# A change to a kernel

A Trainium2 kernel in raw Bass. Each change is traced through the code before it is run; then its result is given, and at the end why.

## The inputs

From the reference program:

~~~python
D_MODEL = 1024
BATCH = 1
SEQ = 256
DEPTH = 2
MEM_LEN = 256
EPS = 1e-6
Q_BLOCK = 128
A_HEADS = 8
A_QK_DIM = 64
A_V_DIM = 2 * A_QK_DIM
A_WIDTH = A_HEADS * A_V_DIM
B_WIDTH = D_MODEL // 2
CONV_W = 3
C_HEADS = 12
C_DIM = 128
C_WIDTH = C_HEADS * C_DIM
X_HEADS = 4
X_DIM = 128
X_WIDTH = X_HEADS * X_DIM
EVEN_MIX = A_WIDTH + B_WIDTH + X_WIDTH
ODD_MIX = C_WIDTH + X_WIDTH
EVEN_IN = 4 * A_WIDTH + 4 * B_WIDTH + 2 * X_WIDTH
ODD_IN = 4 * C_WIDTH + C_HEADS + 2 * X_WIDTH
DEPTH_2 = 1
GRID_W = 64
CTX_LEN = 256
HEAD_DIM = 64
ATTN_HEADS = 8
ATTN_KV_HEADS = 2
GQA_GROUP = ATTN_HEADS // ATTN_KV_HEADS
RET_HEADS = 8
ATTN_WIDTH = ATTN_HEADS * HEAD_DIM
KV_WIDTH = ATTN_KV_HEADS * HEAD_DIM
RET_WIDTH = RET_HEADS * HEAD_DIM
MIX_WIDTH = ATTN_WIDTH + RET_WIDTH
IN_PROJ_WIDTH = ATTN_WIDTH + 2 * KV_WIDTH + 4 * RET_WIDTH
FFN_HIDDEN = -(-8 * D_MODEL // (3 * 256)) * 256
N_MOD = 6
QBLOCK = 128
RET_CHUNK = 128
ROPE_BASE = 10000.0
ATTN_SCALE = HEAD_DIM ** -0.5
def setup_inputs(seed=0):
    out = dict(first_inputs(seed))
    for name, value in second_inputs(seed + 1).items():
        if name != "x":
            out[name + "_2"] = value
    return out
def setup_inputs(seed=0):
    import zlib
    import numpy as np
    out = dict(_drawn_inputs(seed))
    spreads = {}
    factors = {'e_norm_g': 3.112,
     'e_a_q_norm_g': 8.0,
     'e_a_k_norm_g': 8.0,
     'e_a_out_norm_g': 7.789,
     'e_b_conv_b': 8.0,
     'e_x_q_norm_g': 8.0,
     'e_x_k_norm_g': 8.0,
     'e_mem_norm_g': 8.0,
     'o_norm_g': 8.0,
     'o_c_q_norm_g': 8.0,
     'o_c_k_norm_g': 8.0,
     'o_x_q_norm_g': 8.0,
     'o_x_k_norm_g': 8.0,
     'o_mem_norm_g': 8.0,
     'g_post_mix_2': 200.0,
     'g_pre_ffn_2': 86.31,
     'g_post_ffn_2': 190.879,
     'q_norm_g_2': 64.0,
     'k_norm_g_2': 64.0,
     'ctx_2': 3.382,
     'c_ctx_2': 3.86,
     'b_mod_2': 8.0,
     'g_pre_mix_2': 8.0,
     'ret_decay_fwd_2': 8.0,
     'ret_decay_bwd_2': 8.0}
    for name, (base, spread) in spreads.items():
        noise = np.random.default_rng([zlib.crc32(name.encode()), seed]).standard_normal(out[name].shape)
        drawn = base * np.exp(spread * noise) if base else spread * noise
        out[name] = __import__('jax').numpy.asarray(drawn.astype(out[name].dtype))
    for name, factor in factors.items():
        out[name] = (out[name] * factor).astype(out[name].dtype)
    return out
~~~

## The kernel

This version passes the check below. Parts that the changes do not touch are left out, as marked.

~~~python
import math
from contextlib import ExitStack
import numpy as np
import concourse.bass as bass
from concourse import mybir
F32 = mybir.dt.float32
F32R = mybir.dt.float32r
ACT = mybir.ActivationFunctionType
ALU = mybir.AluOpType
AX = mybir.AxisListType
P = 128
D = 1024
T = 256
NT = T // P
KT = D // P
CW = 512
SUBK = 2
RAWK = 4
RAW_SLOTS, SPLIT_SLOTS, LEAD = 3, 4, 3
EPS = 1e-6
LAM_INIT = 0.8 - 0.6 * math.exp(-0.3 * 0)
FFN = 2816
EVEN_Y, ODD_Y, MIX_Y = 2048, 2048, 1024
BIG = -1e30
ROW = dict(e_norm=0, e_mem=8, o_norm=16, o_mem=24, pre_mix=32, pre_ffn=40, b_mod=48, c=96, c_ctx=104,
           conv_w=112, conv_b=124)
ROW2 = dict(aq=0, ak=1, aon=2, exq=3, exk=4, cq=5, ck=6, oxq=7, oxk=8)
CONST = {}
def constants():
# ... lines 30 to 39 left out
    at, out = 0, []
# ... lines 41 to 44 left out
    first = np.concatenate(out, axis=1)
# ... lines 46 to 55 left out
    return first, ret, np.ascontiguousarray(np.concatenate([cc, ss], axis=1))
class Step:
    def __init__(self, kind, panel=None, sub=None, h=None, src=None, dst=None, waits=(), xn=None, ready=None,
                 key=None, scale=None, bias=None, half=None, tile=None, gs=None, c=None, h_evac=None, gate=None,
# ... lines 60 to 66 stand in the diff
        self.tile, self.gs, self.c, self.h_evac, self.gate = tile, gs, c, h_evac, gate
        self.gate_tile, self.tiles, self.prev_s, self.part = gate_tile, tiles, prev_s, part
        self.what, self.after, self.rows, self.chunk, self.u, self.ctx = what, after, rows, chunk, u, ctx
        self.prev, self.mod_read, self.bias_done, self.which, self.mod_sb = prev, mod_read, bias_done, which, mod_sb
# ... lines 71 to 76 stand in the diff
class Sub:
    def __init__(self, i, panel, k0, nk, first, last, waits):
        self.i, self.panel, self.k0, self.nk, self.waits = i, panel, k0, nk, waits
        self.first, self.last = first, last
class Load:
    def __init__(self, i, w, row, nk, col, ncols, read):
        self.i, self.w, self.row, self.nk, self.col, self.ncols, self.read = i, w, row, nk, col, ncols, read
class Head:
    def __init__(self, type, g, j, tile, ready, gain=None, rows=None, part=0, base=0, kT_sb=None):
        self.type, self.g, self.j, self.tile, self.ready = type, g, j, tile, ready
# ... lines 87 to 90 left out
class Plan:
    def __init__(self):
        self.steps = []
        self.count = {}
        self.subs = []
        self.busy = {}
        self.acc_uses = 0
        self.src = {}
# ... lines 99 to 106 left out
    def tick(self, st, *names):
        for n in names:
            self.count[n] = self.count.get(n, 0) + 1
            st.on[n] = self.count[n]
    def step(self, kind, **kw):
        st = Step(kind, **kw)
        self.steps.append(st)
        return st
    def uses(self, st, bank, by):
        st.free[bank] = self.busy.get(bank)
        self.busy[bank] = (by, st.on[by])
    def next_acc(self, st, by):
        st.acc = self.acc_uses % 2
        st.free["acc"] = self.busy.get(("acc", st.acc))
        self.busy[("acc", st.acc)] = (by, st.on[by])
        self.acc_uses += 1
    def panel(self, w, col, ncols, src, evac, orient="tok", kts=KT, opened=False, order=None, put_off=False, **kw):
        pan = Panel(w, col, ncols, src, orient, kts)
        ev = Step("evac_" + evac, panel=pan, **kw)
# ... lines 126 to 132 stand in the diff
                 "mix": ("sq_ready", "sq_ready", "v_evac", "v_evac"), "ffa": ("tanh_ready", "gate_ready"), "ffb": ("ytmp_ready", "yhi_ready", "y_ready")}
        frees = {"norm": "qk_evac", "copy": "v_evac", "gate": "gate_ready", "conv_h": "v_evac", "conv_c": "conv_u",
                 "conv_b": "v_evac", "conv_z": "gate_ready", "resid": "resid_done", "forget": "forget_in",
                 "rope": "rope_done", "normrope": "norm_mid", "ctxkv": "v_evac", "latkv": "v_evac",
                 "mix": "v_evac", "ffa": "gate_ready", "ffb": "ytmp_ready"}
        pan.ev, pan.ticks, pan.frees = ev, ticks[evac], frees[evac]
        pan.acc = self.acc_uses % 2
        pan.free_acc = self.busy.get(("acc", pan.acc))
        self.acc_uses += 1
        pan.done = 0
        pan.put_off = put_off
        if not opened:
            for a, b in order or [(0, kts)]:
                self.parts(pan, a, b)
        return ev
    def parts(self, pan, first, end):
        for k0 in range(first, end, SUBK):
            nk = min(SUBK, end - k0)
            first = pan.done == 0
            pan.done += nk
            waits = []
# ... lines 154 to 160 stand in the diff
            self.subs.append(sub)
            self.steps.append(Step("sub", sub=sub))
            if sub.last:
                ev = pan.ev
                ev.done, ev.acc = len(self.subs), pan.acc
                self.tick(ev, *pan.ticks)
# ... lines 167 to 173 stand in the diff
                    self.put_off.append(ev)
                    if ev.kind == "evac_rope":
                        self.put_off.append(Step("late_half", first=ev))
# ... lines 177 to 188 left out
    def at(self, pos, make, rank=0):
        self.later.setdefault(max(pos, self.pos), []).append((rank, len(self.steps), make))
    def run_due(self, pos):
        for _, _, make in sorted(self.later.pop(pos, []), key=lambda x: x[0]):
            make()
# ... lines 194 to 212 stand in the diff
        self.heads += 1
        self.pending[h.g] = self.pending.get(h.g, 0) + 1
        kind = h.type
# ... lines 216 to 259 left out
        def due(at, make, rank=0):
# ... lines 261 to 327 left out
        for half in range(2):
            self.at(pos, lambda half=half: make(half))
    def residual(self):
        return [(n, self.count[n]) for n in ("resid_done", "post_done") if n in self.count]
    def load(self, what, after=0, rows=0):
        st = self.step("load", what=what, after=after, rows=rows)
        self.tick(st, "loaded_" + what)
        return st
    def mod(self, pos, chunk, ctx=False, gate=False):
# ... lines 337 to 343 left out
        def out():
# ... lines 345 to 348 left out
            st = self.step("mod_out", chunk=chunk, ctx=ctx, gate=gate, mod_read=self.count["mod_read"],
                           bias_done=self.count.get("bias_done", 0))
# ... lines 351 to 357 left out
def make_plan(stop=None):
    pl = Plan()
    def heads(kind, g, evs, base, n, tile0, gap=4, **kw):
        ready = [(s, e.on[s]) for e in evs for s in ("qk_evac", "v_evac") if s in e.on]
        for j in range(n):
            pl.head(Head(kind, g, j, tile0 + j, ready, **kw), base, gap)
# ... lines 364 to 378 stand in the diff
           pl.panel(W, 1536, CW, "x", "norm", gs=64, dst=("g1", 1)),
           pl.panel(W, 2560, CW, "x", "copy", dst=("g1", 2))]
# ... lines 381 to 385 left out
    evs = [pl.panel(W, 6144, CW, "x", "norm", gs=128, dst=("g0", 0)),
           pl.panel("e_w_mem_kv", 0, CW, "side", "norm", gs=128, dst=("g0", 1)),
           pl.panel("e_w_mem_kv", CW, CW, "side", "copy", dst=("g0", 2))]
# ... lines 389 to 395 stand in the diff
    pl.panel(W, 5120, CW, "x", "conv_b", "col")
    ev = pl.panel(W, 5632, CW, "x", "conv_z", "col", tile=8)
    st = pl.step("conv", gate=ev.on["gate_ready"], v_evac=pl.count["v_evac"])
# ... lines 399 to 414 stand in the diff
    pl.panel(W, 6144, 12, "x", "forget")
    pl.step("forget_log")
    def forget_sum():
        st = pl.step("forget_sum")
# ... lines 419 to 424 left out
    for g in range(3):
# ... lines 426 to 432 left out
        if g == 2:
            st = pl.norm_rows("g2", "g2", ("loaded_ctx", 16))
            pl.step("rope_tables")
        evs.append(pl.panel(W, 3072 + CW * g, CW, "x", "copy", dst=(buf, 2)))
# ... lines 437 to 443 stand in the diff
            pl.tick(s, "rows_in", "mask0", "mask1")
            masked["mask1"] = s.on["mask1"]
# ... lines 446 to 454 left out
    outs = [pl.panel("o_w_out", c * CW, CW, "y", "resid", kts=ODD_Y // P, c=c, opened=True) for c in range(2)]
# ... lines 456 to 458 left out
    if stop == 2:
        pl.flush()
# ... lines 461 to 470 stand in the diff
    v_evac = pl.count["v_evac"]
    def ctx_state():
        st = pl.step("ctx_state", v_evac=v_evac)
# ... lines 474 to 485 left out
        st = pl.step("gqa_kT", ready=[("rope_done", lat.on["rope_done"])])
# ... lines 487 to 498 left out
    outs = [pl.panel("w_out_2", c * CW, CW, "y", "mix", kts=MIX_Y // P, c=c, which=0, mod_sb=pl.count["mod_sb"],
# ... lines 500 to 505 left out
    ret_out()
    for o in outs:
# ... lines 508 to 522 stand in the diff
        slot = (j // CW) % 2
# ... lines 524 to 532 stand in the diff
def retention(pl, rq, pos):
    ready = [("rope_done", rq[1].on["rope_done"]), ("v_evac", rq[2].on["v_evac"])]
    turned, queries, scores, out = {}, {}, {}, {}
    def ret_q():
        st = pl.step("ret_q", rope_done=pl.count["rope_done"])
# ... lines 538 to 558 left out
        st = pl.step("ret_norm", half=half, ret_sb=pl.count["ret_sb"])
# ... lines 560 to 562 left out
        st = pl.step("ret_out", half=half, gate_ready=pl.gated[4])
# ... lines 564 to 580 left out
    for st in steps:
# ... lines 582 to 585 left out
        for n, kind, x in held:
# ... lines 587 to 602 left out
def finish(pl):
# ... lines 604 to 611 left out
    for st in pl.steps:
# ... lines 613 to 623 left out
    for st in out:
# ... lines 625 to 638 left out
            st.raw.read = ("mod_read", st.on["mod_read"])
    pl.steps, pl.raws = out, raws
# ... lines 641 to 647 stand in the diff
gq_ps gq_sb gs_ps g_max g_exp g_p gPT_ps gPT_sb go_ps
kfb_ready state_ps state_sb kT_ps kT_sb qfb_ready m_arg m_exp m_ready am_ready ret_sb ret_mid rn_ready
post_done cols_ps cols_sb gains_ready lam_in lam_exp tanh_c lg_exp dec_arg dec_exp setup_pool bias_in bias_done logf_a
taps_done dve_chain act_chain pool_chain stored""".split()
def program(nc, w, out, stop=None):
    first_c, ret_c, rope_c = constants()
    pl = make_plan(stop)
    ctx = ExitStack()
    with ctx:
# ... lines 657 to 666 left out
        xhi, xlo = (sb(n, [P, KT, T], F32R) for n in ("xhi", "xlo"))
        side_at = place[0]
        shi = sb("shi", [P, KT, T], F32R)
        slo_at = place[0]
        slo = sb("slo", [P, KT, T], F32R)
# ... lines 672 to 675 left out
        g2 = sb("g2", [P, 3072])
        zhi = sb("zhi", [P, 6, T], F32R, at=g2_at)
        zlo = sb("zlo", [P, 6, T], F32R, at=g2_at + 6 * T * 4)
        g0, g1 = sb("g0", [P, 3072]), sb("g1", [P, 3072])
        gates = sb("gates", [P, 16, T])
        h_res = sb("h_res", [P, NT, D])
# ... lines 682 to 685 left out
        scr = sb("scr", [P, 1024])
# ... lines 687 to 696 left out
        cols = sb("cols", [P, P + 9])
# ... lines 698 to 701 left out
        modc = sb("modc", [P, 2, 48])
        mcol = {n: sb("mc_" + n, [P, 8]) for n in ("mix_A", "ctx_A", "ffn_A")}
        small = sb("small", [P, 9, 16])
        half_neg = sb("half_neg", [P, 16])
        mixsq = sb("mixsq", [P, 2, NT])
# ... lines 707 to 724 left out
        rows_of = {"g0": g0[:, 0:2048].rearrange("p (t d) -> p t d", t=NT), "h": h_res[:, :, :],
                   "g2": g2[:, 0:2048].rearrange("p (t d) -> p t d", t=NT),
                   "gates": gflat[:, 0:2048].rearrange("p (t d) -> p t d", t=NT)}
# ... lines 728 to 744 left out
        acc = ctx.enter_context(nc.psum_tensor("acc", [P, 4, CW], F32))
# ... lines 746 to 748 left out
        S = {n: ctx.enter_context(nc.semaphore(n)) for n in SEMS}
        def acc2(a, n=CW):
            return acc[:, 2 * a:2 * a + 2, 0:n]
        def acct(a, n=4):
            return acc[:, 2 * a:2 * a + 2, :].rearrange("p b (c t) -> p (b c) t", t=T)[:, 0:n, :]
# ... lines 754 to 759 left out
        def y_part(k0, n, lo, p0=0, p1=P):
            t = ((yhi, zhi), (ylo, zlo))[lo][k0 >= 16]
            return t[p0:p1, k0 % 16:k0 % 16 + n, :]
        def scale_cols(key):
            if isinstance(key, int):
                return cols[:, key:key + 8]
            return {"mix_A": mcol["mix_A"][:, :], "ctx_A": mcol["ctx_A"][:, :], "ffn_A": mcol["ffn_A"][:, :],
                    "mix_B": modc[:, 0, 0:8], "ctx_B": modc[:, 1, 0:8], "ffn_B": modc[:, 0, 24:32]}[key]
# ... lines 768 to 791 left out
        def _(pe):
            mm, tr = nc.tensor.matmul, nc.tensor.transpose
            def wait(pair):
                if pair:
                    pe.wait_ge(S[pair[0]], pair[1])
            def sub(st):
                s, pan = st.sub, st.sub.panel
# ... lines 799 to 803 left out
                if pan.orient == "tok":
                    for t in range(NT):
                        o = acc[:, 2 * pan.acc + t, 0:pan.ncols]
                        for k in range(s.nk):
                            hi, lo = operand(pan.src, s.k0 + k)
                            a, z = s.first and k == 0, s.last and k == s.nk - 1
                            hi, lo = hi[:, t * P:(t + 1) * P], lo[:, t * P:(t + 1) * P]
# ... lines 811 to 813 left out
                else:
                    for c in range(pan.ncols // P):
                        o = acct(pan.acc)[:, c, :]
                        for k in range(s.nk):
                            hi, lo = operand(pan.src, s.k0 + k)
# ... lines 819 to 824 left out
            def setup(st):
                pe.wait_ge(S["loaded_rows"], 16 * 3)
                tr(tp[:, 0:P], rows1, ident)
# ... lines 828 to 838 stand in the diff
                h = st.h
                wait(st.free["tp"])
                for pair in h.ready:
                    wait(pair)
# ... lines 843 to 848 left out
            def scores(st):
                h = st.h
                pe.wait_ge(S["qkT_sb"], st.qkT_sb)
                for b in h.banks:
                    wait(st.free[b])
# ... lines 854 to 1033 left out
        def _(act):
# ... lines 1035 to 1043 left out
            def wait(pair):
                if pair and pair[1] > 0:
                    act.wait_ge(S[pair[0]], pair[1])
            def link(ins):
                chain[0] += 1
                ins.then_inc(S["act_chain"], 1)
                act.wait_ge(S["act_chain"], chain[0])
            def raises(ins, st, name):
                ins.then_inc(S[name], 1)
            def stat(st, i):
                return small[:, 3 * (st.on["rstd_ready"] % 3) + i, :]
            def before_squares(st):
                wait(("ms_ready", st.on["ms_ready"] - 1))
                wait(st.free["scr"])
            def squares(st, parts):
                for t, x in enumerate(parts):
                    ins = f(scr[:, 0:x.shape[1]], x, ACT.Square, accum_out=stat(st, 0)[:, t:t + 1])
                    if t + 1 < len(parts):
                        link(ins)
                ins.then_inc(S["sq_ready"], 1)
            def setup_gains(st):
                act.wait_ge(S["lam_in"], 1)
                f(small[:, 2, 14:16], small[:, 2, 12:14], ACT.Exp).then_inc(S["lam_exp"], 1)
                act.wait_ge(S["cols_sb"], 1)
                f(scol[:, :], cols[:, ROW["c"]:ROW["c"] + 16], ACT.Tanh, scale=0.5).then_inc(S["tanh_c"], 1)
                act.wait_ge(S["gains_ready"], 1)
            def split(st):
# ... lines 1071 to 1073 left out
                    act.wait_ge(S["sub_done"], s.i - SPLIT_SLOTS + 1)
                n = s.panel.ncols
# ... lines 1076 to 1102 stand in the diff
                f(scr[:, :].rearrange("p (t n) -> p t n", t=NT), acc2(st.acc), ACT.Square).then_inc(S["sq_ready"], 1)
            def evac_copy(st):
                act.wait_ge(S["sub_done"], st.done)
                if st.dst == ("g2", 2):
                    wait(("cum_out", 16))
                nc.scalar.copy(grp(*st.dst).rearrange("p (t n) -> p t n", t=NT), acc2(st.acc)).then_inc(S["v_evac"], 1)
            def evac_gate(st):
                act.wait_ge(S["sub_done"], st.done)
                n = st.panel.ncols // P
                f(gates[:, st.tile:st.tile + n, :], acct(st.acc, n), ACT.Tanh, scale=0.5).then_inc(S["tanh_ready"], 1)
            def evac_conv_h(st):
                act.wait_ge(S["sub_done"], st.done)
                nc.scalar.copy(g2[:, 0:1024].rearrange("p (c t) -> p c t", t=T), acct(st.acc)).then_inc(S["v_evac"], 1)
            def evac_conv_b(st):
                act.wait_ge(S["sub_done"], st.done)
# ... lines 1118 to 1239 left out
            def evac_mix(st):
                act.wait_ge(S["sub_done"], st.done)
                wait(st.free["scr"])
                f(scr[:, 0:CW], acc2(st.acc)[:, 0, :], ACT.Square, accum_out=mixsq[:, st.c, 0:1])\
                    .then_inc(S["sq_ready"], 1)
                wait(("v_evac", st.on["v_evac"] - 1))
                wait(("sq_ready", st.on["sq_ready"] - 1))
                f(scr[:, 0:CW], acc2(st.acc)[:, 1, :], ACT.Square, accum_out=mixsq[:, st.c, 1:2])\
                    .then_inc(S["sq_ready"], 1)
            def evac_ffb(st):
# ... lines 1250 to 1253 left out
            does = {"setup_gains": setup_gains, "split": split, "rows_norm": rows_norm, "rows_T": rows_T,
                    "evac_norm": evac_norm, "evac_normrope": evac_norm, "evac_copy": evac_copy, "evac_gate": evac_gate,
                    "evac_conv_z": evac_gate, "evac_ffa": evac_gate, "evac_conv_h": evac_conv_h,
                    "evac_conv_b": evac_conv_b, "conv": conv, "forget_log": forget_log, "forget_sum": forget_sum, "qkT": qkT_,
# ... lines 1258 to 1264 stand in the diff
        @block.vector
        def _(dve):
            tt, ts, stt = nc.vector.tensor_tensor, nc.vector.tensor_scalar, nc.vector.scalar_tensor_tensor
            chain = [0]
            def wait(pair):
                if pair and pair[1] > 0:
                    dve.wait_ge(S[pair[0]], pair[1])
            def link(ins):
                chain[0] += 1
                ins.then_inc(S["dve_chain"], 1)
                dve.wait_ge(S["dve_chain"], chain[0])
            def stat(st, i):
                return small[:, 3 * (st.on["rstd_ready"] % 3) + i, :]
# ... lines 1278 to 1280 left out
            def mean_rstd(st, n, size):
                mean(st, n, size)
                wait(("rstd_ready", st.on["rstd_ready"]))
# ... lines 1284 to 1287 left out
                nc.vector.tensor_copy(cols[:, :], tp[:, 0:P + 9]).then_inc(S["cols_sb"], 1)
            def setup_gains(st):
# ... lines 1290 to 1293 left out
                nc.vector.tensor_reduce(small[:, 2, 12:14], prod, AX.X, ALU.add).then_inc(S["lam_in"], 1)
# ... lines 1295 to 1301 left out
                dve.wait_ge(S["lam_exp"], 1)
                stt(neglam[:, :], small[:, 2, 15:16], -LAM_INIT, small[:, 2, 14:15], ALU.add, ALU.subtract)
                dve.wait_ge(S["tanh_c"], 1)
                link(stt(scol[:, :], scol[:, :], 1.0, cols[:, ROW["c"]:ROW["c"] + 16], ALU.add, ALU.mult))
                ts(scol[:, :], scol[:, :], 0.5, None, ALU.mult).then_inc(S["gains_ready"], 1)
                dve.wait_ge(S["gains_ready"], 1)
            def split(st):
                s, n = st.sub, st.sub.panel.ncols
                dve.wait_ge(S["hi_ready"], s.i + 1)
# ... lines 1311 to 1342 stand in the diff
                n, gs = 1024 // st.gs, st.gs
                wait(("sq_ready", st.on["sq_ready"]))
                link(nc.vector.tensor_reduce(stat(st, 0)[:, 0:n], heads_of(scr[:, :], n, gs), AX.X, ALU.add))
                mean(st, n, gs)
            def evac_norm_late(st):
                n, gs = 1024 // st.gs, st.gs
                wait(("rstd_ready", st.on["rstd_ready"]))
                tt(heads_of(grp(*st.dst), n, gs), acc2(st.acc).rearrange("p t (h d) -> p (t h) d", d=gs),
                   across(stat(st, 2)[:, 0:n], [P, n, gs]), ALU.mult).then_inc(S["qk_evac"], 1)
            def evac_gate(st):
                wait(("tanh_ready", st.on["tanh_ready"]))
                n = st.panel.ncols // P
                g = gates[:, st.tile:st.tile + n, :]
                stt(g, g, 1.0, acct(st.acc, n), ALU.add, ALU.mult).then_inc(S["gate_ready"], 1)
# ... lines 1357 to 1376 left out
            def conv(st):
                bb, y = (g2[:, a:a + 1024].rearrange("p (c t) -> p c t", t=T) for a in (1024, 2048))
                wait(("taps_done", 1))
                wait(("v_evac", st.v_evac))
                link(tt(y, y, bb, ALU.mult))
                wait(("gate_ready", st.gate))
                stt(y, y, 0.5, gates[:, 8:12, :], ALU.mult, ALU.mult).then_inc(S["ytmp_ready"], 1)
                wait(("yhi_ready", st.on["yhi_ready"]))
# ... lines 1385 to 1394 stand in the diff
                    .then_inc(S["forget_in"], 1)
            def forget_log(st):
                wait(("forget_in", 1))
                link(ts(fe[:, :, :], fx[:, :, :], -1.0, None, ALU.mult))
                tt(fe[:, :, :], fe[:, :, :], fx[:, :, :], ALU.min).then_inc(S["logf_a"], 1)
            def forget_sum(st):
                wait(("logf_e", 1))
                stt(logf[:, :, :], fx[:, :, :], 0.0, fe[:, :, :], ALU.min, ALU.subtract).then_inc(S["logf_ready"], 1)
# ... lines 1403 to 1496 left out
            def mod(st):
                raw_wait(dve, st.raw)
                half = RAWK // 2
                for k in range(st.part * half, st.part * half + half):
                    for v in range(2 if st.ctx else 1):
                        c = scol[:, 8 * v + RAWK * st.u + k:8 * v + RAWK * st.u + k + 1]
                        src = raw[:, st.raw.i % RAW_SLOTS, k, :]
                        if st.u == 0 and k == 0:
                            ins = ts(macc[:, v, :], src, c, None, ALU.mult)
                        else:
                            ins = stt(macc[:, v, :], src, c, macc[:, v, :], ALU.mult, ALU.add)
# ... lines 1508 to 1512 left out
            def mod_bias(st):
                wait(("bias_in", 16 * st.on["bias_in"]))
                tt(macc[0:1, 0, :], macc[0:1, 0, :], macc[0:1, 1, :], ALU.add).then_inc(S["bias_done"], 1)
            def mod_out(st):
                wait(("mod_ps", st.on["mod_ps"]))
                c = st.chunk
                if st.gate:
                    which = c >= 6
                    dve.wait_ge(S["loaded_post_ffn" if which else "loaded_post_mix"], 16)
                    g = post_gain[which][:, (c % 2) * CW:(c % 2 + 1) * CW]
                    tt(g, tp[:, :], g, ALU.mult).then_inc(S["mod_sb"], 1)
                    return
                for v in range(2 if st.ctx else 1):
                    last = tt(modc[:, v, 4 * c:4 * c + 4], opsum[:, 4 * v:4 * v + 4],
                              cols[:, ROW["b_mod"] + 4 * c:ROW["b_mod"] + 4 * c + 4], ALU.add)
                last.then_inc(S["mod_sb"], 1)
            def mod_cols(st):
                wait(("mod_sb", st.mod_sb))
                for name, v, at, g in ((("mix_A", 0, 8, "pre_mix"), ("ctx_A", 1, 8, "pre_mix"))
                                       if st.which == "mix" else (("ffn_A", 0, 32, "pre_ffn"),)):
                    link(stt(mcol[name][:, :], modc[:, v, at:at + 8], 1.0, cols[:, ROW[g]:ROW[g] + 8],
                             ALU.add, ALU.mult))
            def rope_tables(st):
                dve.wait_ge(S["loaded_rope"], 16 * 3)
                base = ropes["ret"]
                for i, n in enumerate(("q", "k")):
                    g = growb[:, 64 * i:64 * i + 64]
# ... lines 1540 to 1544 left out
            def evac_kv(st):
                ctx_side = st.kind == "evac_ctxkv"
                wait(("sq_ready", st.on["sq_ready"]))
                link(nc.vector.tensor_reduce(stat(st, 0)[:, 0:4], heads_of(scr[:, 0:256], 4, 64), AX.X, ALU.add))
                mean_rstd(st, 4, 64)
                tmp = scr[:, 256:512].rearrange("p (t h d) -> p t h d", t=NT, h=2)
# ... lines 1551 to 1554 left out
                dst = (ctx_k if ctx_side else lat_k).rearrange("p t (h d) -> p t h d", h=2)
# ... lines 1556 to 1660 left out
            def ret_out(st):
                wait(("rt_ps", st.on["rt_ps"]))
                z = scr[:, 0:512].rearrange("p (k t) -> p k t", t=T)
                wait(("gate_ready", st.gate_ready))
# ... lines 1665 to 1669 left out
            def evac_mix(st):
                dve.wait_ge(S["sub_done"], st.done)
                wait(("mod_sb", st.mod_sb))
                c = slice(st.c * CW, (st.c + 1) * CW)
                tt(mixed[:, 1, c], acc2(st.acc)[:, 1, :], post_gain[st.which][:, c], ALU.mult).then_inc(S["v_evac"], 1)
# ... lines 1675 to 1683 stand in the diff
                        ALU.mult, ALU.add).then_inc(S["post_done"], 1)
            def evac_ffb(st):
                dve.wait_ge(S["sub_done"], st.done)
                wait(st.free["scr"])
                n = len(st.tiles)
                z = scr[:, 0:n * T].rearrange("p (k t) -> p k t", t=T)
                wait(("gate_ready", st.gate))
# ... lines 1691 to 1712 left out
            def wait(pair):
                if pair and pair[1] > 0:
                    pool.wait_ge(S[pair[0]], pair[1])
# ... lines 1716 to 1811 left out
~~~

## The check

Each version is built for the chip and then run in the instruction-level simulator with its race detector on. The run must end, and the outputs must be finite and agree with the reference within bounds. A version can fail by a data race, a semaphore race, a deadlock, NaN or inf, wrong values, a read of memory that it has not written, or a refusal by the build. The simulator fills memory that was never written with NaN and refuses most reads of bytes that still belong to an earlier tile. The race detector takes semaphore waits and drains, with what follows from them, as order. Queue order serves between TensorE's matmuls and transposes, except in the row-tile case below; on another engine it does not order a compute instruction's write after an earlier compute instruction's read, whatever the distance. It also counts as data races, when nothing orders them, two engines on one PSUM bank and 32-partition quadrant, reads included; two matmuls from different row tiles of one tiling mode into one bank and quadrant; and two Pool instructions in which different Q7 cores both read or both write the same 16 partitions, the cores being counted from each operand's start partition. A wait on an engine's compute instruction covers its earlier compute instructions. Most reads of SBUF or PSUM bytes last written under another tensor's name are refused, padding included.

## Change 1, to the kernel above

~~~diff
--- before.py
+++ after.py
@@ -60,7 +60,7 @@
                  gate_tile=None, tiles=None, prev_s=None, part=None, what=None, after=0, rows=0, chunk=None,
                  u=None, ctx=None, prev=None, mod_read=None, bias_done=None, which=None, mod_sb=None,
                  v_evac=None, g=None, rope_done=None, qfb=None, prev_o=None, qkT_sb=None, m_ready=None,
-                 am_ready=None, ret_sb=None, gate_ready=None, first=None, sq_ready=None):
+                 am_ready=None, ret_sb=None, gate_ready=None, first=None, sq_ready=None, both=False, summed=None, q=0):
         self.kind, self.on, self.free = kind, {}, {}
         self.panel, self.sub, self.h, self.src, self.dst, self.waits = panel, sub, h, src, dst, waits
         self.xn, self.ready, self.key, self.scale, self.bias, self.half = xn, ready, key, scale, bias, half
@@ -71,6 +71,7 @@
         self.v_evac, self.g, self.rope_done, self.qfb, self.prev_o = v_evac, g, rope_done, qfb, prev_o
         self.qkT_sb, self.m_ready, self.am_ready, self.ret_sb = qkT_sb, m_ready, am_ready, ret_sb
         self.gate_ready, self.first, self.sq_ready = gate_ready, first, sq_ready
+        self.both, self.summed, self.q = both, summed, q
 class Panel:
     def __init__(self, w, col, ncols, src, orient, kts):
         self.w, self.col, self.ncols, self.src, self.orient, self.kts = w, col, ncols, src, orient, kts
@@ -126,7 +127,7 @@
         ticks = {"norm": ("sq_ready", "ms_ready", "rstd_ready", "qk_evac"), "copy": ("v_evac",),
                  "gate": ("tanh_ready", "gate_ready"), "conv_h": ("v_evac",), "conv_c": ("conv_u",),
                  "conv_b": ("v_evac",), "conv_z": ("tanh_ready", "gate_ready"),
-                 "resid": ("resid_done",), "forget": ("forget_in",),
+                 "resid": ("resid_done", "resid_done", "sq_ready", "sq_ready"), "forget": ("forget_in",),
                  "rope": ("rope_done",), "normrope": ("sq_ready", "ms_ready", "rstd_ready", "norm_mid", "rope_done"),
                  "ctxkv": ("sq_ready", "ms_ready", "rstd_ready", "norm_mid", "v_evac", "rope_done"),
                  "latkv": ("sq_ready", "ms_ready", "rstd_ready", "norm_mid", "v_evac", "rope_done"),
@@ -154,7 +155,7 @@
             if first:
                 waits += [pan.free_acc] if pan.free_acc else []
             if pan.src in self.src:
-                waits.append(("rt_lo", self.src[pan.src] - (k0 < 4)))
+                waits.append(("rt_lo", self.src[pan.src] - 3 + k0 // 2))
             if pan.src == "y":
                 waits.append(("y_ready", max(self.tile_ready[k] for k in range(k0, k0 + nk))))
             sub = Sub(len(self.subs), pan, k0, nk, first, pan.done == pan.kts, waits)
@@ -167,7 +168,7 @@
                 self.busy[("acc", pan.acc)] = (pan.frees, ev.on[pan.frees])
                 scr_by = {"evac_norm": "ms_ready", "evac_rope": "rope_done", "evac_normrope": "rope_done",
                           "evac_ctxkv": "rope_done", "evac_latkv": "rope_done", "evac_ffb": "y_ready",
-                          "evac_mix": "sq_ready"}.get(ev.kind)
+                          "evac_mix": "sq_ready", "evac_resid": "sq_ready"}.get(ev.kind)
                 if scr_by:
                     self.uses(ev, "scr", scr_by)
                 if pan.put_off:
@@ -194,19 +195,30 @@
     def flush(self):
         while self.later:
             self.run_due(min(self.later))
-    def norm_rows(self, src, dst, *waits):
-        st = self.step("rows_norm", src=src, dst=dst, waits=waits)
-        self.tick(st, "sq_ready", "ms_ready", "rstd_ready", "rows_ready")
-        self.uses(st, "scr", "sq_ready")
+    def norm_rows(self, src, dst, *waits, both=False, summed=None):
+        st = self.step("rows_norm", src=src, dst=dst, waits=waits, both=both, summed=summed)
+        if summed is None:
+            self.tick(st, "sq_ready")
+        self.tick(st, "ms_ready", "rstd_ready", "rows_ready")
+        if both:
+            self.tick(st, "rows_ready", "rows_act", "rows_act")
+        if summed is None:
+            self.uses(st, "scr", "sq_ready")
         return st
-    def transposed(self, xn, ready, key, scale, bias=None):
-        for half in range(2):
-            st = self.step("rows_T", xn=xn, ready=ready, key=key, scale=scale, bias=bias, half=half)
+    def transposed(self, norm, key, scale, bias=None):
+        for q in range(4):
+            ready = [(n, norm.on[n] - 1 + q // 2 if norm.both else norm.on[n])
+                     for n in ("rows_ready", "rows_act") if n in norm.on]
+            st = self.step("rows_T", xn=norm.dst, ready=ready, key=key, scale=scale, bias=bias, q=q)
             self.tick(st, "rt_ps", "rt_hi", "rt_lo")
             if bias is not None:
-                self.tick(st, "rt_tmp")
                 self.uses(st, "scr", "rt_lo")
-            self.next_acc(st, "rt_tmp" if bias is not None else "rt_lo")
+            if q % 2 == 0:
+                self.next_acc(st, "rt_lo")
+                acc = st.acc
+            else:
+                st.acc, st.free["acc"] = acc, None
+                self.busy[("acc", acc)] = ("rt_lo", st.on["rt_lo"])
         self.src[key] = st.on["rt_lo"]
     def head(self, h, pos, gap=4):
         h.n = self.heads
@@ -364,15 +376,15 @@
             base += gap
         return base
     pl.step("setup")
-    st = pl.norm_rows("g0", "g0", ("loaded_x0", 16), ("loaded_x1", 16))
-    pl.transposed("g0", st.on["rows_ready"], "x", ROW["e_norm"])
+    st = pl.norm_rows("g0", "g0", ("loaded_x0", 16), ("loaded_x1", 16), both=True)
+    pl.transposed(st, "x", ROW["e_norm"])
     pl.step("setup_gains")
     W = "e_w_in"
     evs = [pl.panel(W, 0, CW, "x", "norm", gs=64, dst=("g0", 0))]
     stm = pl.norm_rows("h", "h", ("loaded_h", 16))
     evs += [pl.panel(W, 1024, CW, "x", "norm", gs=64, dst=("g0", 1)),
             pl.panel(W, 2048, CW, "x", "copy", dst=("g0", 2))]
-    pl.transposed("h", stm.on["rows_ready"], "side", ROW["e_mem"])
+    pl.transposed(stm, "side", ROW["e_mem"])
     b = heads("A", "g0", evs, pl.pos, 4, 0)
     pl.panel(W, 3072, CW, "x", "gate", "col", tile=0)
     evs = [pl.panel(W, 512, CW, "x", "norm", gs=64, dst=("g1", 0)),
@@ -389,7 +401,7 @@
     b = heads("X", "g0", evs, max(b, pl.pos), 4, 12, gain="ex")
     pl.panel(W, 6656, CW, "x", "gate", "col", tile=12)
     ch = pl.panel(W, 4096, CW, "x", "conv_h", "col")
-    pl.transposed("h", stm.on["rows_ready"], "side", ROW["o_mem"])
+    pl.transposed(stm, "side", ROW["o_mem"])
     pl.load("x", rows=pl.count["rt_ps"])
     pl.panel(W, 4608, CW, "x", "conv_c", "col", h_evac=ch.on["v_evac"])
     pl.step("conv_taps")
@@ -399,16 +411,16 @@
     pl.tick(st, "ytmp_ready", "yhi_ready", "y_ready")
     for k in range(8, 12):
         pl.tile_ready[k] = st.on["y_ready"]
-    for c in range(2):
-        pl.panel("e_w_out", c * CW, CW, "y", "resid", kts=EVEN_Y // P, c=c, order=[(0, 8), (12, 16), (8, 12)])
+    outs = [pl.panel("e_w_out", c * CW, CW, "y", "resid", kts=EVEN_Y // P, c=c, order=[(0, 8), (12, 16), (8, 12)])
+            for c in range(2)]
     assert not any(pl.pending.values())
     if stop == 1:
         pl.flush()
         pl.step("store")
         return finish(pl)
-    st = pl.norm_rows("h", "gates", *pl.residual())
+    st = pl.norm_rows("h", "gates", both=True, summed=outs)
     evs = [pl.panel("o_w_mem_kv", CW, CW, "side", "copy", dst=("g1", 2))]
-    pl.transposed("gates", st.on["rows_ready"], "x", ROW["o_norm"])
+    pl.transposed(st, "x", ROW["o_norm"])
     evs.append(pl.panel("o_w_mem_kv", 0, CW, "side", "norm", gs=128, dst=("g1", 1)))
     pl.tile_ready = {}
     W = "o_w_in"
@@ -437,7 +449,7 @@
         if g == 2:
             assert set(range(4)) <= set(pl.chunks)
             pl.step("mod_cols", which="mix", mod_sb=pl.count["mod_sb"])
-            pl.transposed("g2", st.on["rows_ready"], "side", "ctx_A", "ctx_B")
+            pl.transposed(st, "side", "ctx_A", "ctx_B")
         masked = {}
         def make_rows(g=g, masked=masked):
             s = pl.step("forget_rows", g=g, prev=pl.count.get("s_rd", 0))
@@ -461,10 +473,10 @@
         pl.step("store")
         return finish(pl)
     pl.load("ret", after=pl.count["o_ps"])
-    st = pl.norm_rows("h", "gates", *pl.residual())
+    st = pl.norm_rows("h", "gates", both=True, summed=[o.panel.ev for o in outs])
     pl.step("decays")
     pl.panel(V, 1280, CW, "side", "copy", dst=("g2", 0))
-    pl.transposed("gates", st.on["rows_ready"], "x", "mix_A", "mix_B")
+    pl.transposed(st, "x", "mix_A", "mix_B")
     pl.tile_ready = {}
     q = pl.panel(V, 0, CW, "x", "normrope")
     pl.panel(V, 1792, CW, "side", "copy", dst=("g2", 1))
@@ -508,15 +520,15 @@
         pl.parts(o.panel, 6, 8)
     assert set(pl.chunks) == set(range(10))
     pl.tile_ready = {}
-    st = pl.step("post", sq_ready=pl.count["sq_ready"], v_evac=pl.count["v_evac"])
+    st = pl.step("post", summed=outs, v_evac=pl.count["v_evac"])
     pl.tick(st, "ms_ready", "rstd_ready", "post_done", "post_done")
     if stop == 3:
         pl.step("store")
         return finish(pl)
     pl.load("post_ffn", after=pl.count["o_ps"])
-    st = pl.norm_rows("h", "gates", *pl.residual())
+    st = pl.norm_rows("h", "gates", *pl.residual(), both=True)
     pl.step("mod_cols", which="ffn", mod_sb=pl.count["mod_sb"])
-    pl.transposed("gates", st.on["rows_ready"], "x", "ffn_A", "ffn_B")
+    pl.transposed(st, "x", "ffn_A", "ffn_B")
     pl.mod(pl.mod(pl.pos + 8, 10, gate=True), 11, gate=True)
     for j in range(0, FFN, CW):
         n = min(CW, FFN - j)
@@ -524,9 +536,10 @@
         a = pl.panel("w_ffn_in", j, n, "x", "ffa", "col", tile=4 * slot)
         pl.panel("w_ffn_in", FFN + j, n, "x", "ffb", "col", gate_tile=4 * slot, gate=a.on["gate_ready"],
                  tiles=list(range(j // P, (j + n) // P)))
+    outs = []
     for c in range(2):
-        pl.panel("w_ffn_out", c * CW, CW, "y", "mix", kts=FFN // P, c=c, which=1, mod_sb=pl.count["mod_sb"])
-    st = pl.step("post", sq_ready=pl.count["sq_ready"], v_evac=pl.count["v_evac"])
+        outs.append(pl.panel("w_ffn_out", c * CW, CW, "y", "mix", kts=FFN // P, c=c, which=1, mod_sb=pl.count["mod_sb"]))
+    st = pl.step("post", summed=outs, v_evac=pl.count["v_evac"])
     pl.tick(st, "ms_ready", "rstd_ready", "post_done", "post_done")
     pl.step("store")
     return finish(pl)
@@ -641,7 +654,7 @@
     return pl
 SEMS = """raw_loaded0 raw_loaded1 raw_loaded2 loaded_rows loaded_first loaded_x0 loaded_x1 loaded_h loaded_x loaded_ctx loaded_rope
 loaded_ret loaded_post_mix loaded_post_ffn hi_ready lo_ready sub_done mod_read mod_ps mod_sb
-sq_ready ms_ready rstd_ready rows_ready rt_ps rt_hi rt_lo rt_tmp qk_evac v_evac tanh_ready gate_ready
+sq_ready ms_ready rstd_ready rows_ready rows_act rt_ps rt_hi rt_lo qk_evac v_evac tanh_ready gate_ready
 conv_u resid_done forget_in rope_done norm_mid ytmp_ready yhi_ready y_ready
 qkT_ps qkT_sb s_ps s_rd mx_ready exp_ready p_ready PT_ps PT_sb o_ps on_ready oT_ps
 logf_ready logf_e cum_ps cum_sb cum_sb2 cum_out rows_in mask0 mask1
@@ -828,11 +841,12 @@
                 mm(tp[:, P:P + 9], rows2, ident[0:9, 0:9], is_transpose=True).then_inc(S["cols_ps"], 1)
             def rows_T(st):
                 wait(st.free["acc"])
-                pe.wait_ge(S["rows_ready"], st.ready)
-                for k in range(4):
+                for pair in st.ready:
+                    wait(pair)
+                for k in range(2):
                     for t in range(NT):
-                        kk = 4 * st.half + k
-                        last = tr(acct(st.acc)[:, k, t * P:(t + 1) * P],
+                        kk = 2 * st.q + k
+                        last = tr(acct(st.acc)[:, kk % 4, t * P:(t + 1) * P],
                                   rows_of[st.xn][:, t, kk * P:(kk + 1) * P], ident)
                 last.then_inc(S["rt_ps"], 1)
             def qkT_(st):
@@ -1076,27 +1090,42 @@
                 nc.scalar.copy(whi[:, s.i % SPLIT_SLOTS, 0:s.nk, 0:n],
                                raw[:, s.raw.i % RAW_SLOTS, s.koff:s.koff + s.nk, 0:n]).then_inc(S["hi_ready"], 1)
             def rows_norm(st):
-                before_squares(st)
+                if st.summed is None:
+                    before_squares(st)
+                    for t in range(NT):
+                        for name, value in st.waits:
+                            if name != f"loaded_x{1 - t}":
+                                wait((name, value - (name == "post_done" and t == 0)))
+                        ins = f(scr[:, :], rows_of[st.src][:, t, :], ACT.Square, accum_out=stat(st, 0)[:, t:t + 1])
+                        if t == 0:
+                            link(ins)
+                    ins.then_inc(S["sq_ready"], 1)
+                if st.both:
+                    wait(("rstd_ready", st.on["rstd_ready"]))
+                    for c in (slice(0, CW), slice(CW, D)):
+                        f(rows_of[st.dst][:, 1, c], rows_of[st.src][:, 1, c], ACT.Copy, scale=stat(st, 2)[:, 1:2])\
+                            .then_inc(S["rows_act"], 1)
+            def rows_T(st):
+                hi = (xhi if st.key == "x" else shi)[:, 2 * st.q:2 * st.q + 2, :]
+                wait(("rt_ps", st.on["rt_ps"]))
+                a = scale_cols(st.scale)
+                b = None if st.bias is None else scale_cols(st.bias)
+                for k in range(2):
+                    kk = 2 * st.q + k
+                    if b is None:
+                        last = f(hi[:, k, :], acct(st.acc)[:, kk % 4, :], ACT.Copy, scale=a[:, kk:kk + 1])
+                    else:
+                        last = f(hi[:, k, :], acct(st.acc)[:, kk % 4, :], ACT.Identity, scale=a[:, kk:kk + 1],
+                                 bias=b[:, kk:kk + 1])
+                last.then_inc(S["rt_hi"], 1)
+            def evac_resid(st):
+                wait(st.free["scr"])
                 for t in range(NT):
-                    for name, value in st.waits:
-                        if name != f"loaded_x{1 - t}":
-                            wait((name, value - (name == "post_done" and t == 0)))
-                    ins = f(scr[:, :], rows_of[st.src][:, t, :], ACT.Square, accum_out=stat(st, 0)[:, t:t + 1])
-                    if t == 0:
-                        link(ins)
-                ins.then_inc(S["sq_ready"], 1)
-            def rows_T(st):
-                hi = (xhi if st.key == "x" else shi)[:, 4 * st.half:4 * st.half + 4, :]
-                if st.bias is None:
-                    wait(("rt_ps", st.on["rt_ps"]))
-                    c = scale_cols(st.scale)
-                    for k in range(4):
-                        last = f(hi[:, k, :], acct(st.acc)[:, k, :], ACT.Copy,
-                                 scale=c[:, 4 * st.half + k:4 * st.half + k + 1])
-                else:
-                    wait(("rt_tmp", st.on["rt_tmp"]))
-                    last = nc.scalar.copy(hi, scr[:, :].rearrange("p (k t) -> p k t", t=T))
-                last.then_inc(S["rt_hi"], 1)
+                    wait(("resid_done", st.on["resid_done"] - 1 + t))
+                    if t == 1:
+                        wait(("sq_ready", st.on["sq_ready"] - 1))
+                    f(scr[:, 0:CW], h_res[:, t, st.c * CW:(st.c + 1) * CW], ACT.Square,
+                      accum_out=mixsq[:, st.c, t:t + 1]).then_inc(S["sq_ready"], 1)
             def evac_norm(st):
                 act.wait_ge(S["sub_done"], st.done)
                 before_squares(st)
@@ -1258,7 +1287,7 @@
                     "late_exp": late_exp, "g_q": g_q, "g_exps": g_exps, "g_PT": g_PT, "g_pv": g_pv, "PT": PT, "pv": pv, "oT": oT, "decays": decays, "ctx_state": ctx_state,
                     "evac_ctxkv": evac_kv, "evac_latkv": evac_kv, "gqa_kT": gqa_kT, "ret_T": ret_T,
                     "ret_T2": ret_T2, "ret_decay": ret_decay, "ret_pv": ret_pv, "ret_norm": ret_norm, "ret_out": ret_out,
-                    "evac_mix": evac_mix, "evac_ffb": evac_ffb}
+                    "evac_mix": evac_mix, "evac_resid": evac_resid, "evac_ffb": evac_ffb}
             for st in pl.steps:
                 if st.kind in does:
                     does[st.kind](st)
@@ -1311,32 +1340,46 @@
                 slot = s.i % SPLIT_SLOTS
                 tt(wlo[:, slot, 0:s.nk, 0:n], raw[:, s.raw.i % RAW_SLOTS, s.koff:s.koff + s.nk, 0:n],
                    whi[:, slot, 0:s.nk, 0:n].bitcast(F32), ALU.subtract).then_inc(S["lo_ready"], 1)
+            def panels_rstd(st, done):
+                wait(("sq_ready", done[0].on["sq_ready"]))
+                link(ts(stat(st, 0)[:, 0:NT], mixsq[:, 0, :], 1.0 / D, EPS, ALU.mult, ALU.add))
+                wait(("sq_ready", done[1].on["sq_ready"]))
+                stt(stat(st, 1)[:, 0:NT], mixsq[:, 1, :], 1.0 / D, stat(st, 0)[:, 0:NT], ALU.mult, ALU.add)\
+                    .then_inc(S["ms_ready"], 1)
+                wait(("rstd_ready", st.on["rstd_ready"]))
             def rows_norm(st):
-                wait(("sq_ready", st.on["sq_ready"]))
-                mean_rstd(st, NT, D)
+                if st.summed is None:
+                    wait(("sq_ready", st.on["sq_ready"]))
+                    mean_rstd(st, NT, D)
+                else:
+                    panels_rstd(st, st.summed)
+                dst, src = rows_of[st.dst], rows_of[st.src]
+                if st.both:
+                    for c in (slice(0, CW), slice(CW, D)):
+                        ts(dst[:, 0, c], src[:, 0, c], stat(st, 2)[:, 0:1], None, ALU.mult).then_inc(S["rows_ready"], 1)
+                    return
                 for t in range(NT):
-                    last = ts(rows_of[st.dst][:, t, :], rows_of[st.src][:, t, :], stat(st, 2)[:, t:t + 1], None,
-                              ALU.mult)
+                    last = ts(dst[:, t, :], src[:, t, :], stat(st, 2)[:, t:t + 1], None, ALU.mult)
                 last.then_inc(S["rows_ready"], 1)
             def rows_T(st):
-                k0 = 4 * st.half
-                hi, lo = (t[:, k0:k0 + 4, :] for t in ((xhi, xlo) if st.key == "x" else (shi, slo)))
+                k0 = 2 * st.q
+                hi, lo = (t[:, k0:k0 + 2, :] for t in ((xhi, xlo) if st.key == "x" else (shi, slo)))
                 a = scale_cols(st.scale)
                 if st.bias is None:
                     wait(("rt_hi", st.on["rt_hi"]))
-                    for k in range(4):
-                        last = stt(lo[:, k, :], acct(st.acc)[:, k, :], a[:, k0 + k:k0 + k + 1],
+                    for k in range(2):
+                        last = stt(lo[:, k, :], acct(st.acc)[:, (k0 + k) % 4, :], a[:, k0 + k:k0 + k + 1],
                                    hi[:, k, :].bitcast(F32), ALU.mult, ALU.subtract)
                     last.then_inc(S["rt_lo"], 1)
                     return
                 b = scale_cols(st.bias)
-                tmp = scr[:, :].rearrange("p (k t) -> p k t", t=T)
+                tmp = scr[:, st.q % 2 * CW:st.q % 2 * CW + CW].rearrange("p (k t) -> p k t", t=T)
                 wait(("rt_ps", st.on["rt_ps"]))
                 wait(st.free["scr"])
-                for k in range(4):
-                    last = ts(tmp[:, k, :], acct(st.acc)[:, k, :], a[:, k0 + k:k0 + k + 1],
+                for k in range(2):
+                    last = ts(tmp[:, k, :], acct(st.acc)[:, (k0 + k) % 4, :], a[:, k0 + k:k0 + k + 1],
                               b[:, k0 + k:k0 + k + 1], ALU.mult, ALU.add)
-                last.then_inc(S["rt_tmp"], 1)
+                link(last)
                 wait(("rt_hi", st.on["rt_hi"]))
                 tt(lo, tmp, hi.bitcast(F32), ALU.subtract).then_inc(S["rt_lo"], 1)
             def evac_norm(st):
@@ -1385,10 +1428,11 @@
                 tt(ylo[:, 8:12, :], y, yhi[:, 8:12, :].bitcast(F32), ALU.subtract).then_inc(S["y_ready"], 1)
             def evac_resid(st):
                 dve.wait_ge(S["sub_done"], st.done)
-                if st.on["resid_done"] == 1:
+                if st.on["resid_done"] == 2:
                     dve.wait_ge(S["loaded_x"], 16)
-                r = h_res[:, :, st.c * CW:(st.c + 1) * CW]
-                tt(r, acc2(st.acc), r, ALU.add).then_inc(S["resid_done"], 1)
+                for t in range(NT):
+                    r = h_res[:, t, st.c * CW:(st.c + 1) * CW]
+                    tt(r, acc2(st.acc)[:, t, :], r, ALU.add).then_inc(S["resid_done"], 1)
             def evac_forget(st):
                 dve.wait_ge(S["sub_done"], st.done)
                 tt(fx[:, :, :], acc2(st.acc, 12), fbb[:, :].unsqueeze(1).to_broadcast([P, NT, 12]), ALU.add)\
@@ -1675,9 +1719,7 @@
                 wait(("sq_ready", st.on["sq_ready"] - 1))
                 tt(mixed[:, 0, c], acc2(st.acc)[:, 0, :], post_gain[st.which][:, c], ALU.mult).then_inc(S["v_evac"], 1)
             def post(st):
-                wait(("sq_ready", st.sq_ready))
-                link(tt(stat(st, 0)[:, 0:NT], mixsq[:, 0, :], mixsq[:, 1, :], ALU.add))
-                mean_rstd(st, NT, D)
+                panels_rstd(st, [x.panel.ev for x in st.summed])
                 wait(("v_evac", st.v_evac))
                 for t in range(NT):
                     stt(h_res[:, t, :], mixed[:, t, :], stat(st, 2)[:, t:t + 1], h_res[:, t, :],
~~~

### Trace

1. The diff, hunk by hunk.
 - `Step` gains `both`, `summed`, `q`.
 - Panel ticks: "resid" becomes two `resid_done` and two `sq_ready`.
 - The sub wait on `rt_lo` becomes `src - 3 + k0 // 2`.
 - `scr` users gain `evac_resid`, released by `sq_ready`.
 - `norm_rows` gains the `both` and `summed` paths. `transposed` makes four quarter steps, drops `rt_tmp` and shares one acc between two quarters.
 - `make_plan` callers pass the norm step, the panel lists and `both=True`.
 - `SEMS`: `rows_act` in, `rt_tmp` out.
 - PE `rows_T`: two k tiles per step, a list of waits.
 - ACT: `rows_norm` scales row tile 1, `rows_T` reads PSUM in both cases, `evac_resid` is new and writes `scr` and `mixsq`.
 - DVE: `panels_rstd`, halved `rows_norm`, quartered `rows_T`, per-tile `evac_resid`, `post` through `panels_rstd`.

2. Do the quarter counts agree? Four steps tick `rt_lo`, so with the final count n the quarters end at n-3, n-2, n-1, n. A sub with k0=0 waits n-3, k0=2 waits n-2, k0=6 waits n. `SUBK` is 2, so each sub needs exactly tiles 2q and 2q+1. This closes.

3. Does PE `rows_T` read finished rows? With `both`, `rows_ready` and `rows_act` each tick twice, and `ready` is `on - 1 + q // 2`. Quarters 0 and 1 use kk 0 to 3, columns 0 to 511, which is the first slice. Quarters 2 and 3 use columns 512 to 1023, the second slice. DVE writes tile 0 under `rows_ready`, ACT writes tile 1 under `rows_act`, and PE waits on both. Without `both`, only `rows_ready` is in `norm.on` and its final value is awaited. This holds.

4. Accumulators in `transposed`: q=0 takes an acc through `next_acc` and q=1 reuses it with `free["acc"] = None`; `busy` ends at q=1's `rt_lo`. The index `kk % 4` puts q=0 in slots 0, 1 and q=1 in slots 2, 3. A slot is 256 fp32, 1 KiB, so q=0 fills bank 2a and q=1 fills bank 2a+1. While q=0 is being drained PE writes the other bank, so PE against the drains is clean.

5. `evac_resid`: DVE adds tile t and raises `resid_done`; ACT waits `on - 1 + t`, so t=0 awaits the first add and t=1 the second. The second square overwrites `scr[:, 0:CW]` after `wait(("sq_ready", st.on["sq_ready"] - 1))`, which is the first one's increment. `free["scr"]` covers the earlier user, and `("resid_done", on)` frees the acc after both adds. The loaded-x test becomes `== 2`, the last count of the first panel, so it still fires on the first panel. This closes.

6. `panels_rstd`: `done[0].on["sq_ready"]` is the last square of panel 0, `done[1]` likewise of panel 1, so both `mixsq` rows are written before they are read. The sum is m0/D + EPS + m1/D. `link` orders the read of stat 0. Is `mixsq` overwritten too early by a later panel? ACT waits `rstd_ready` in the `both` path, and that value depends on `ms_ready`, raised after the DVE reads. The rstd computation itself is in left-out lines. Nothing wrong shows here.

7. ACT scaling in `rows_norm`: for "g0" in place, ACT writes tile 1 after `rstd_ready`, which follows `sq_ready` and so both squares. `stat(st, 2)[:, 1:2]` is a per-partition scale in SBUF, legal for an ACTIVATE. With dst "gates", the write to tile 1 comes after `rstd_ready`, which follows `ms_ready` on DVE and thus earlier DVE reads of those tiles.

8. `rows_T` without bias. ACT: `wait(("rt_ps", ...))`, two reads of PSUM, then `rt_hi`. DVE: `wait(("rt_hi", ...))`, then the `stt` reading the same PSUM. The two engines take turns on the bank.

9. `rows_T` with bias, first trip "g2" with "ctx_A", "ctx_B", q=0, acc a. ACT:
 `wait(("rt_ps", st.on["rt_ps"]))`, then `f(hi[:, k, :], acct(st.acc)[:, kk % 4, :], ACT.Identity, ...)` for k=0, 1: reads of bank 2a, all partitions.
 DVE: `wait(("rt_ps", st.on["rt_ps"]))`, `wait(st.free["scr"])`, then `ts(tmp[:, k, :], acct(st.acc)[:, (k0 + k) % 4, :], ...)` for k=0, 1: reads of bank 2a, all partitions.
 Is there an order between these reads? DVE's wait on `rt_hi` stands after the two `ts` and the `link`, so it does not place them after ACT's reads. ACT waits on nothing that DVE raises after the `ts`; the deleted `wait(("rt_tmp", ...))` was that edge, and in the old code ACT then read `scr` rather than PSUM.

10. Can `free["scr"]` supply the order? For q=0 it names an increment by an earlier step; for q=1 it names q=0's `rt_lo`, which follows q=0's `rt_hi` only. None can come after this quarter's ACT reads. So for q=0 both engines are released by the same `rt_ps` increment. At q=1 the same pair meets on bank 2a+1; q=2 and q=3 repeat it on the next acc. The "mix_A" and "ffn_A" transposes do likewise.

11. Does a read against a read matter? The Trainium skill's PSUM page states that ScalarE and VectorE on one bank and quadrant at once raise `PSUM_COLLISION`, reads against reads included. The check counts that pair as a data race. Different columns would not help, and here even the columns match.

12. Remaining places: `tmp` alternates between halves of `scr`, with `free["scr"]` also waiting for the preceding `rt_lo`; `link(last)` orders the two `ts` before the `tt`. `hi` is written by ACT after `rt_ps`, which covers earlier matmul reads of `xhi` or `shi`. `post` takes `x.panel.ev`, the step carrying `sq_ready`. No deadlock or new value error shows.

13. Weighing: the bias form of `rows_T` leaves ACT and DVE reading one PSUM bank with no edge between them, in every schedule, from the context transpose on. Everything before it closes, as far as the printed lines show. The forecast is a PSUM bank conflict reported as a data race.

Verdict before the run: it fails with a data race (chance of passing: 4 in 100).

### Result

The version read memory that it had not written, or went out of bounds.

~~~text
RuntimeError: Attempt to read data for sbuf tensor mc_ctx_A_89 (id: 46) accessed memory that's uninitialized
~~~

## Trying a fix

The message says that a read of `mc_ctx_A`, the scale columns `mcol["ctx_A"]`, found bytes not yet written. DVE writes them in `mod_cols`. With "ctx_A", the new ACT `rows_T` reads them as `scale=a[:, kk:kk + 1]` after `wait(("rt_ps", ...))` alone. The transposes need only the normalised rows, so `rt_ps` can come before `mod_cols`. The removed ACT wait on `rt_tmp` came after DVE's own use of the columns, and ACT then read only `scr`. Steps 9 to 11 found the bank conflict left by the same removal, but not this read. A repair must put ACT after both `mod_cols` and DVE's PSUM reads. An increment on the last `ts` does both, for "mix_A" and "ffn_A" too; a wait for `mod_cols` alone would leave the conflict.

~~~diff
--- before.py
+++ after.py
@@ -213,4 +213,5 @@
             self.tick(st, "rt_ps", "rt_hi", "rt_lo")
             if bias is not None:
+                self.tick(st, "rt_tmp")
                 self.uses(st, "scr", "rt_lo")
             if q % 2 == 0:
@@ -655,5 +656,5 @@
 SEMS = """raw_loaded0 raw_loaded1 raw_loaded2 loaded_rows loaded_first loaded_x0 loaded_x1 loaded_h loaded_x loaded_ctx loaded_rope
 loaded_ret loaded_post_mix loaded_post_ffn hi_ready lo_ready sub_done mod_read mod_ps mod_sb
-sq_ready ms_ready rstd_ready rows_ready rows_act rt_ps rt_hi rt_lo qk_evac v_evac tanh_ready gate_ready
+sq_ready ms_ready rstd_ready rows_ready rows_act rt_ps rt_hi rt_lo rt_tmp qk_evac v_evac tanh_ready gate_ready
 conv_u resid_done forget_in rope_done norm_mid ytmp_ready yhi_ready y_ready
 qkT_ps qkT_sb s_ps s_rd mx_ready exp_ready p_ready PT_ps PT_sb o_ps on_ready oT_ps
@@ -1111,4 +1112,6 @@
                 a = scale_cols(st.scale)
                 b = None if st.bias is None else scale_cols(st.bias)
+                if b is not None:
+                    wait(("rt_tmp", st.on["rt_tmp"]))
                 for k in range(2):
                     kk = 2 * st.q + k
@@ -1380,5 +1383,5 @@
                     last = ts(tmp[:, k, :], acct(st.acc)[:, (k0 + k) % 4, :], a[:, k0 + k:k0 + k + 1],
                               b[:, k0 + k:k0 + k + 1], ALU.mult, ALU.add)
-                link(last)
+                last.then_inc(S["rt_tmp"], 1)
                 wait(("rt_hi", st.on["rt_hi"]))
                 tt(lo, tmp, hi.bitcast(F32), ALU.subtract).then_inc(S["rt_lo"], 1)
~~~

`rt_tmp` rises once per biased quarter, after `mod_cols` and both PSUM reads, so ACT finds its columns written and the bank free. `rt_hi` then follows `rt_tmp`, which orders the `ts` writes before the final `tt` without the link. DVE raises `rt_tmp` before it waits on `rt_hi`, so no cycle arises. PE reuses the bank after `rt_lo`. The remaining risk is a later fault in the `both` or `summed` paths, which the stopped run may not have reached. Chance of passing: 85 in 100.

The patched version passed the check.

The run confirms that the patched version passes, which was not run on a chip. The patch cures the uninitialised read: `rt_tmp` puts ACT behind `mod_cols`. By the code it also closes the bank conflict, though no run tested that alone. It gives up the overlap of the two engines' reads in the biased quarters and brings back the removed semaphore; ACT still computes `hi` straight from PSUM. The sentence that a repair must put ACT after DVE's PSUM reads was too strict: the two engines' reads need an order, and DVE could instead have waited for `rt_hi` before its `ts` calls, with a separate wait putting ACT after `mod_cols`.

## Why change 1 failed

The rule comes from the check and the run's message: a read needs its writer ordered before it. The Trainium skill's overview says that engines synchronise only through semaphores. Before the change DVE itself read the columns, behind its own `link` waits in `mod_cols`, and ACT copied from `scr` after `rt_tmp`. A chip lacks the edge as well and could scale with stale bytes; not run.

The trace in hindsight. Step 9 was right about the bank but incomplete. It cut the ACT call to `ACT.Identity, ...`, dropping `scale=a[:, kk:kk + 1]` and the bias, and traced only the PSUM operand. That ACT might read these columns was assumed. Step 7 had checked the scale operand of `rows_norm`, but no step did so here. Step 12 ("No deadlock or new value error shows") was therefore false, and so was the verdict that the run would report a data race. "Everything before it closes" in step 13 is not refuted, since the fault lies in the bias form itself.

The fault that the trace forecast, ACT and DVE reading one PSUM bank without order, stands by the code, the check's rule and the skill's PSUM page, though the run reported the other fault. The patched version does not have it: ACT waits for `rt_tmp`, raised on DVE's last `ts`. "In every schedule" in step 13 holds for the missing edge; an overlap in time is only possible.

To carry over. When work moves to another engine, list every operand of the moved instruction, per-partition scale and bias columns included, and find the wait, or chain of waits, that orders each one's writer before the new reader. An order that the old engine kept by its own waits, as DVE did here with `link`, serves the new engine only if a wait of its own, direct or through others, follows that write.
